# A change to a kernel

A Trainium2 kernel in raw Bass. Each change is traced through the code before it is run; then its result is given, and at the end why.

## The inputs

From the reference program:

~~~python
D_MODEL = 1024
BATCH = 1
SEQ = 512
DEPTH = 2
CHUNK = 64
N_MEM = 256
ROPE_THETA = 10000.0
LN_EPS = 1e-5
POOL_GROUPS = 4
POOL_GROUP_DIM = 128
POOL_WINDOWS = (2, 4, 8, 16)
POOL_WIDTH = POOL_GROUPS * POOL_GROUP_DIM
ATT_HEADS = 8
ATT_HEAD_DIM = 64
ATT_WIDTH = ATT_HEADS * ATT_HEAD_DIM
IDX_HEADS = 8
IDX_HEAD_DIM = 64
TOPK_MAX = 256
Q_BLOCK = 128
MEM_HEADS = 4
MEM_HEAD_DIM = 128
MEM_WIDTH = MEM_HEADS * MEM_HEAD_DIM
N_BRANCH = 3
BRANCH_WIDTH = 512
IN_WIDTHS = (POOL_WIDTH, ATT_WIDTH, ATT_WIDTH, ATT_WIDTH, IDX_HEADS * IDX_HEAD_DIM,
             IDX_HEAD_DIM, IDX_HEADS, MEM_WIDTH, N_BRANCH * D_MODEL)
D_IN = sum(IN_WIDTHS)
N_EXPERTS = 16
N_GROUPS = 4
EXPERTS_PER_GROUP = N_EXPERTS // N_GROUPS
TOP_K_EXPERTS = 2
GROUP_SCORE_TOPK = 2
D_EXPERT = 512
MOE_BLOCK = 128
DN_ALPHA = (2 * DEPTH) ** 0.25
DN_BETA = (8 * DEPTH) ** -0.25
DEPTH_2 = 1
D_MIX = D_MODEL
GDN_HEADS = 4
GDN_HEAD_DIM = 128
GDN_WIDTH = GDN_HEADS * GDN_HEAD_DIM
CONV_WIDTH = 5
def setup_inputs(seed=0):
    out = dict(first_inputs(seed))
    for name, value in second_inputs(seed + 1).items():
        if name != "x":
            out[name + "_2"] = value
    return out
def setup_inputs(seed=0):
    import zlib
    import numpy as np
    out = dict(_drawn_inputs(seed))
    spreads = {}
    factors = {'b_in': 2.771,
     'pool_scale': 7.681,
     'ffn1_norm_2': 6.005,
     'mix_norm_2': 4.627,
     'gdn_norm_w_2': 7.745,
     'q_norm_w_2': 8.0,
     'k_norm_w_2': 8.0,
     'rel_bias_2': 3.894,
     'ffn2_norm_2': 7.851}
    for name, (base, spread) in spreads.items():
        noise = np.random.default_rng([zlib.crc32(name.encode()), seed]).standard_normal(out[name].shape)
        drawn = base * np.exp(spread * noise) if base else spread * noise
        out[name] = jnp.asarray(drawn.astype(out[name].dtype))
    for name, factor in factors.items():
        out[name] = (out[name] * factor).astype(out[name].dtype)
    return out
~~~

## The kernel

This version passes the check below. Parts that the changes do not touch are left out, as marked.

~~~python
import concourse.bass as bass
import concourse.mybir as mybir
from contextlib import ExitStack
F32 = mybir.dt.float32
I32 = mybir.dt.int32
U32 = mybir.dt.uint32
ACT = mybir.ActivationFunctionType
ALU = mybir.AluOpType
AX = mybir.AxisListType
P = 128
S = 512
D = 1024
KC = D // P
NT = S // P
DEPTH = 2
N_MEM = 256
HEADS, HEAD_DIM = 8, 64
MEM_HEADS, MEM_DIM = 4, 128
N_SEL = 128
N_EXP, GROUPS, PER_GROUP = 16, 4, 4
D_EXP = 512
MOE_BLOCK = 64
COLS = P // MOE_BLOCK
N_BLK = (2 * S + N_EXP * (MOE_BLOCK - 1)) // MOE_BLOCK
N_TILE = (N_BLK + COLS - 1) // COLS
OUT_OF = N_BLK // 2
LAST = (N_BLK - 1) * MOE_BLOCK
assert N_BLK % 2 == 1 and N_TILE % 2 == 0
DN_ALPHA = (2 * DEPTH) ** 0.25
LN_EPS, EPS = 1e-5, 1e-6
D_FF = 2816
FC = D_FF // P
CH = 64
NCH = S // CH
GH = 4
UN = 2 * GH
LEVELS = 6
CONV = 5
BIG_NEG = -1e30
LOWEST = -3e38
SLOTS, PAIR = 3, 2 * KC * P
LAYER_PAIRS = 39
LAYER_USES = LAYER_PAIRS // SLOTS
TAIL_PAIRS = 87
assert LAYER_PAIRS % SLOTS == TAIL_PAIRS % SLOTS == 0
PIECES, UP_PIECES = 6, 4
SLOT = PIECES * PAIR
FW, DW = D_EXP // COLS, D // COLS
RELAY = KC * (D_EXP - FW)
assert RELAY == 4 * (D - DW)
G_POOL, G_Q, G_MQ, G_K, G_IQ, G_IK, G_V, G_IW, N_G = 0, 4, 8, 12, 16, 20, 21, 25, 26
MEM_GROUPS = 8
LIN_LAYER = MEM_GROUPS + N_G
ROT_GROUPS = [*range(G_IQ, G_IQ + 4), G_IK, *range(G_Q, G_Q + 4), *range(G_K, G_K + 4)]
N_ROT, ROT_IDX = len(ROT_GROUPS), 5
ORDER = [*range(G_IQ, G_IQ + 4), G_IK, G_IW, *range(G_Q, G_Q + 4), *range(G_K, G_K + 4), *range(G_POOL, G_POOL + 4),
         *range(G_V, G_V + 4), *range(G_MQ, G_MQ + 4)]
AT_MV, AT_IW, AT_SCORE, AT_ROT, AT_VT = 5, 7, {8: 1, 13: 2, 18: 3}, {12: 5, 17: 9}, 24
N_TOP = NT - 1
assert P <= N_SEL
H_Q, H_K, H_SQ, H_SK, H_V, H_Z, H_SV, H_AB, N_H = 0, 4, 8, 12, 16, 20, 24, 28, 30
CONV_GROUPS = [*range(H_Q, H_Q + 8), *range(H_V, H_V + 4)]
N_NORM = 16
ATT = HEADS + MEM_HEADS
def keys(b):
    return (b + 1) * P
LOGIT_BANKS = (0, 1, 6, 7)
OUT_BANKS = (0, 1, 6, 7, 2, 3, 4, 5)
TWO_PI = 6.283185307179586
PI_A, PI_B = 6.28125, 0.0019350051879882812
PI_C = TWO_PI - PI_A - PI_B
ROUND = 12582912.0
def two_blocks(nc, a, out):
    ctx = ExitStack()
    with ctx:
        def sb(name, cols, dt=F32, rows=P):
            return ctx.enter_context(nc.sbuf_tensor(name, [rows, cols], dt))
        def sem(name):
            return ctx.enter_context(nc.semaphore(name))
        cst = sb("cst", 6 * P)
        identity, ones, block_ones, rot, reverse, tri = (cst[:, c * P:(c + 1) * P] for c in range(6))
        cos_t, sin_t = sb("cos_t", S), sb("sin_t", S)
        streamed = sb("streamed", SLOTS * PAIR)
        ring = [streamed[:, s * PAIR:(s + 1) * PAIR] for s in range(SLOTS)]
        xT = sb("xT", KC * S)
        xtok = sb("xtok", NT * D)
        arena = sb("arena", 30 * S + 13312)
        big, sr = arena[:, 0:30 * S], arena[:, 30 * S:30 * S + 13312]
        am = sb("am", KC * S)
        lnw = sb("lnw", NT * S)
# ... lines 91 to 93 left out
        inv_freq, blk_iota = sb("inv_freq", 1), sb("blk_iota", N_BLK)
        before = sb("before", PER_GROUP * PER_GROUP)
        iw_tok = sb("iw_tok", NT * 8)
        top8 = sb("top8", 8)
# ... lines 98 to 113 left out
        pb = [ctx.enter_context(nc.psum_tensor(f"pb{i}", [P, S], F32)) for i in range(8)]
        xs_dram = nc.dram_tensor("xs_dram", (N_TILE * P, D), F32).ap()
        ys_dram = nc.dram_tensor("ys_dram", (N_BLK * MOE_BLOCK, D), F32).ap()
        rel_dram = nc.dram_tensor("rel_dram", (HEADS, P, 1024), F32)
        def grp(t, g, n=1, w=S):
            if isinstance(g, int):
                return t[:, g * w:(g + n) * w]
            return t[:, bass.ds(g * w, n * w)]
        def cut(ap, n):
            return ap.rearrange("p (g n) -> p g n", n=n)
        at = [0]
        def take(cols, rows=P):
            at[0] += cols
            assert at[0] <= 13312, at[0]
            return sr[0:rows, at[0] - cols:at[0]]
        adm = am[:, 0:NT * S]
        memT = am[:, NT * S:NT * S + KC * N_MEM]
        mk, mv, mvf = take(4 * N_MEM), take(2 * S), take(4 * N_MEM)
        at_idx = at[0]
        relu2 = [take(S) for _ in range(2)]
        score, work = take(S), take(S)
        lg = [take(S) for _ in range(4)]
        pT = [take(S) for _ in range(2)]
        tmp = [take(S) for _ in range(2)]
        pw_b = take(S)
        vtok = grp(big, N_G, 4)
        merged = grp(big, G_K, 8)
        ln_par = lnw[:, :]
        xs = [xT[:, s * D:(s + 1) * D] for s in range(2)]
        xsT = [xT[:, (2 + s) * D:(3 + s) * D] for s in range(2)]
        sil, hid, hT = (am[:, c * FW:(c + 1) * FW] for c in range(3))
        ysb = [am[:, 3 * FW + s * DW:3 * FW + (s + 1) * DW] for s in range(2)]
        assert 3 * FW + 2 * DW <= NT * S
        yg = [[arena[:, SLOT + (2 * t + k) * D:SLOT + (2 * t + k + 1) * D] for k in range(2)] for t in range(NT)]
        def piece(e, p):
            at = (0 if e % 2 else SLOT) + p * PAIR
            return arena[:, at:at + PAIR]
        assert at[0] == 2 * SLOT - 30 * S + S
        rt = take(1024)
        sel, sel_b, last_sel, last_b, last_selT = (take(S) for _ in range(5))
        w1_relay, w3_relay = streamed[:, 0:RELAY], streamed[:, RELAY:2 * RELAY]
        w2_relay = streamed[:, 2 * RELAY:3 * RELAY]
        rat = [0]
        def rtile(cols):
            rat[0] += cols
            return rt[:, rat[0] - cols:rat[0]]
        r_score, r_biased, r_rank, r_pick, r_t = (rtile(NT * N_EXP) for _ in range(5))
        r_one, r_u = [rtile(NT * N_EXP) for _ in range(2)], [rtile(NT * N_EXP) for _ in range(2)]
        r_gsum, r_grank, r_nblk, r_end = (rtile(N_EXP) for _ in range(4))
        r_cmp = [sel, sel_b]
        r_pre = rtile(NT * N_EXP)
        r_sum, r_dest, r_last, r_blk = rtile(NT), rtile(2 * NT), rtile(2 * NT), rtile(N_BLK)
        r_half, r_tab = rtile(N_BLK), rtile(3 * N_BLK + N_EXP)
        assert rat[0] <= 1024 and max(NT * GROUPS * PER_GROUP ** 2, N_BLK * N_EXP) <= S
        xns = [sr[:, 0:KC * S], xtok[:, :], xtok[:, :], xtok[:, :]]
        sq_sum = am[:, 0:S]
        primed = stat[:, 63:64]
        at[0] = HEADS * 896 + NT * S + 2 * S
        sgl = [take(S) for _ in range(3)]
        sq2 = [take(S) for _ in range(2)]
        rs = take(S)
        at[0] = 0
        hank = take(HEADS * 896)
        v2 = take(NT * S)
        rel_oh = v2[0:32, 0:1024]
        log_count = v2[0:HEADS, 1024:2047]
        rel_row = sr[0:HEADS, at[0]:at[0] + 1023]
        lg2 = [take(S) for _ in range(4)]
        pT2 = [take(S) for _ in range(2)]
        ctmp = [pT2[0], pT2[1]]
        nsq = lg2[0:2]
        nrm = am[:, :]
        at[0] = 0
        ks, qs, vs, eg, kbF = (take(UN * CH) for _ in range(5))
        qg = [take(UN * CH) for _ in range(2)]
        dg, db, dT, lT, lbT, Tm, Mm, Am = (take(GH * CH) for _ in range(8))
        inT = [take(GH * CH) for _ in range(2)]
        vB, resid, vn = (take(GH * P) for _ in range(3))
        kdec = [take(GH * P) for _ in range(2)]
        st = [take(UN * P) for _ in range(2)]
        LW = GH * CH
        msk = am[:, 0:(LEVELS + 1) * LW]
        cat = xtok[:, :]
        of, ob = cat[:, 0:4 * S], lnw[:, :]
        loaded, rope_loaded, mem_loaded, x_loaded = sem("constants_loaded"), sem("positions_loaded"), sem("memory_loaded"), sem("x_loaded")
# ... lines 199 to 222 left out
        last_picked, last_turned, last_copied = sem("last_block_picked"), sem("last_block_turned"), sem("last_block_copied")
        last_summed, last_added = sem("last_block_summed"), sem("last_block_added")
        xs_scattered = sem("xs_scattered")
        xs_loaded = [sem(f"xs_loaded{s}") for s in range(2)]
# ... lines 227 to 243 left out
        ab_tr, ab_ready, sp_ready, g_ready, gc_ready, gc_done = (
            sem(n) for n in ("ab_transposed", "ab_ready", "softplus_ready", "g_ready", "g_cumsum", "g_done"))
        g_staged, g_diag, g_rows, g_eg, g_diff, g_dexp = (sem("delta_" + n) for n in (
            "staged", "diagonals", "rows", "row_exps", "differences", "decays"))
        g_kv_used, g_mats = sem("delta_kv_used"), sem("delta_mats")
        g_a, g_am, g_up, g_tm = (sem("delta_" + n) for n in ("level_product", "level_copied", "level_update", "level_done"))
        g_r, g_rsub, g_vnm, g_vn, g_out, g_o, g_state = (sem("delta_" + n) for n in (
            "state_part", "residual", "new_values", "new_values_copied", "output", "output_copied", "state"))
        o_sum, o_sq, o_ss, o_var, o_std, o_done = (
            sem(n) for n in ("o_sum", "o_sq", "o_sumsq", "o_var", "o_std", "o_done"))
        out_stored = sem("out_stored")
        passed = sem("waits_passed")
        ROPE_CONSTS = [(work.bitcast(I32), a["positions"].partition_broadcast(P)), (inv_freq[:, :], a["inv_freq"])]
        CONSTS = [
            (cst[:, :], a["cst"]), (bias_p[:, :], a["bias_p"]),
            (pool_scale[:, :], a["pool_scale"]), (pool_rec[:, :], a["pool_rec"]), (bias_g[:, :], a["bias_g"]),
            (w_router[:, :], a["w_router"]), (r_bias[:, :], a["router_bias"].partition_broadcast(P)),
            (blk_iota[:, :], a["blk_iota"]), (before[:, :], a["before"]), (ln_T[:, :], a["ln_T"]), (normw[:, :], a["normw"]),
            (conv_w[:, :], a["conv_w"]), (gn_w[:, :], a["gn_w"]), (qk_w[:, :], a["qk_w"]),
            (rel_b[:, :], a["rel_b"]),
            (alog[:, :], a["a_log"].partition_broadcast(P)), (dtb[:, :], a["dt_bias"].partition_broadcast(P)),
            (gtri[:, :], a["gtri"]),
        ]
        N_CONST = 16 * len(CONSTS)
        def block_values(eng, b):
            off = eng.value_load(blk_tab[0:1, b:b + 1], min_val=0, max_val=SLOT)
            even = eng.value_load(blk_tab[0:1, N_BLK + b:N_BLK + b + 1], min_val=32, max_val=32 * N_EXP // 2)
            odd = eng.value_load(blk_tab[0:1, 2 * N_BLK + b:2 * N_BLK + b + 1], min_val=32, max_val=32 * N_EXP // 2)
            return off, even, odd
        def wait_expert(eng, l, values, m):
            for q in range(2):
                eng.wait_ge(expert_loaded[q][m], l * (16 * N_EXP) + values[1 + q])
                alone(eng)
        def alone(eng):
            eng.sem_inc(passed, 1)
        block = ctx.enter_context(nc.Block())
        @block.sync
        def _(sp):
            sp.dma_start(memT, a["memT"]).then_inc(mem_loaded, 16)
            with sp.Fori(0, DEPTH) as l:
                def stream(first, n):
                    with sp.Fori(first, first + n) as i:
                        for s in range(SLOTS):
                            sp.wait_ge(slot_free, l * LAYER_PAIRS + i * SLOTS + s + 1)
                            sp.dma_start(ring[s], a["w_layer"][bass.ds(l * LAYER_PAIRS + i * SLOTS + s, 1)]
                                         .rearrange("a p n -> p (a n)")).then_inc(w_loaded[s], 16)
                def load_up(e, p):
                    sp.dma_start(piece(e, p), a["w_moe"][bass.ds((l * N_EXP + e) * PIECES + p, 1)]
                                 .rearrange("a p n -> p (a n)")).then_inc(expert_loaded[e % 2][p // 2], 16)
# ... lines 293 to 332 left out
        def _(pool):
            zero = lnw[:, 0:D]
            nc.gpsimd.memset(zero, 0.0).then_inc(zero_ready, 1)
            pool.wait_ge(x_loaded, 16)
            pool.dma_start(xtok[:, :], a["xtok"]).then_inc(xtok_loaded, 16)
            pool.wait_ge(zero_ready, 1)
            with pool.Fori(0, N_TILE) as j:
                pool.dma_start(xs_dram[bass.ds(j * P, P), :], zero).then_inc(xs_zeroed, 16)
            pool.dma_start(ys_dram[LAST:LAST + MOE_BLOCK, :], zero[0:MOE_BLOCK, :]).then_inc(xs_zeroed, 16)
            pool.wait_ge(xs_zeroed, 16 * (N_TILE + 1))
            def scale_rows(m):
                pool.wait_ge(ln_loaded, 16 * (m + 1))
                alone(pool)
                for t in range(NT):
                    pool.wait_ge(xtr_ready, m * NT + t + 1)
                    alone(pool)
                    x = grp(xtok, t, 1, D)
                    nc.gpsimd.tensor_tensor(x, x, ln_par[:, 0:D], ALU.mult)
                    pool.drain()
                    last = nc.gpsimd.tensor_tensor(x, x, ln_par[:, D:2 * D], ALU.add)
                last.then_inc(tok_done, 1)
            with pool.Fori(0, DEPTH) as l:
# ... lines 355 to 359 left out
                def load_down(e, p):
                    pool.dma_start(piece(e, p), a["w_moe"][bass.ds((l * N_EXP + e) * PIECES + p, 1)]
                                   .rearrange("a p n -> p (a n)")).then_inc(expert_loaded[e % 2][p // 2], 16)
# ... lines 363 to 374 left out
                for k in range(2):
                    for t in range(NT):
                        pool.indirect_dma_start(
                            out=xs_dram, out_offset=bass.IndirectOffsetOnAxis(
                                ap=dest[:, k * NT + t:k * NT + t + 1].bitcast(U32), axis=0),
                            in_=grp(xtok, t, 1, D), in_offset=None).then_inc(xs_scattered, 16)
                pool.wait_ge(xs_scattered, l * 128 + 128)
                pool.dma_start(ln_par, a["ln_par"][bass.ds(2 * l + 1, 1), :].rearrange("a n -> (a n)").partition_broadcast(P)).then_inc(ln_loaded, 16)
# ... lines 383 to 397 left out
                for s in range(2):
                    pool.wait_ge(y_stored[s], 16 * COLS * OUT_OF * (l + 1) + 1)
                    alone(pool)
                for t in range(NT):
# ... lines 402 to 419 left out
        def _(pe):
            mm = nc.tensor.matmul
            def pair(j, l=None, i=0, per=1):
                base = DEPTH * LAYER_USES if l is None else l * LAYER_USES
                pe.wait_ge(w_loaded[j % SLOTS], (base + (j // SLOTS + 1) + i * per) * 16)
                return ring[j % SLOTS]
            def unit(w, u, k):
                return w[:, (u * KC + k) * P:(u * KC + k + 1) * P]
            def linear(w, u, rhs, n, bank, cols=S, norm=None):
                pe.wait_ge(lin_free, n + 1)
                for k in range(KC):
                    if norm is not None:
                        pe.wait_ge(xn_ready, norm * KC + k + 1)
                    last = mm(pb[bank][:, 0:cols], unit(w, u, k), rhs[:, k * cols:(k + 1) * cols],
                              start=(k == 0), stop=(k == KC - 1))
                    if k == 0 and u == 0:
                        last.then_inc(slot_free, 1)
                last.then_inc(lin_ready, 1)
            def transpose_tile(m, t):
                pe.wait_ge(normed, m * NT + t + 1)
                if t >= 2:
                    pe.wait_ge(xT_ready, m * KC + 2 * (t - 1) + 1)
                alone(pe)
                for k in range(KC):
                    last = nc.tensor.transpose(pb[2 * (t % 2) + k // 4][:, k % 4 * P:(k % 4 + 1) * P], xtok[:, t * D + k * P:t * D + (k + 1) * P], identity)
                last.then_inc(xtr_ready, 1)
# ... lines 446 to 478 left out
            with pe.Fori(0, DEPTH) as l:
# ... lines 480 to 486 left out
                def rotate(n):
                    if n >= 4:
                        pe.wait_ge(rot_used, l * N_ROT + n - 3)
                        alone(pe)
                    mm(pb[2 + n % 4][:], rot, grp(big, ROT_GROUPS[n]), start=True, stop=True).then_inc(rot_ready, 1)
# ... lines 492 to 545 left out
                def logits(x, bank):
                    b, h = divmod(x, ATT)
                    if h < HEADS:
                        r, c = 64 * (h % 2), h // 2 * S
                        return mm(bank[:, 0:keys(b)], big[r:r + 64, G_Q * S + c + b * P:G_Q * S + c + (b + 1) * P],
                                  big[r:r + 64, G_K * S + c:G_K * S + c + keys(b)], start=True, stop=True)
                    h -= HEADS
                    return mm(bank[:, 0:N_MEM], big[:, (G_MQ + h) * S + b * P:(G_MQ + h) * S + (b + 1) * P], mk[:, h * N_MEM:(h + 1) * N_MEM], start=True, stop=True)
# ... lines 554 to 569 left out
                with pe.Fori(0, 3) as n:
                    for q in range(2):
                        for d in range(4):
# ... lines 573 to 582 left out
                            if d % 2:
                                ub = 3 * (d // 2) + 2
                                w = pair(17 + 3 * q + ub // 2, l, n, 2)
                                for e in range(2):
                                    pe.wait_ge(br_free, c + e)
                                    for k in range(4):
                                        last = mm(pb[4 + e][:], unit(w, ub % 2, e * 4 + k), grp(big, n * 4 + k), start=(k == 0), stop=(k == 3))
                                        if k == 0 and e == 0 and ub % 2 == 0:
                                            last.then_inc(slot_free, 1)
                                    last.then_inc(br_ready, 1)
                def route_tile(t):
                    pe.wait_ge(xT_ready, 2 * l * KC + 2 * (t + 1) + 1)
                    alone(pe)
                    for k in range(KC):
                        last = mm(pb[4][:, t * N_EXP:(t + 1) * N_EXP], xT[:, k * S + t * P:k * S + (t + 1) * P],
                                  w_router[:, k * N_EXP:(k + 1) * N_EXP], start=(k == 0), stop=(k == KC - 1))
                    return last
                pe.wait_ge(merged_ready, (l + 1) * 24)
                for n in range(2):
                    for j in range(2):
                        w = pair(35 + 2 * n + j, l)
                        for x in range(4 * NT):
                            t, k = (x // 4, x % 4) if j else (x % NT, x // NT)
                            last = mm(pb[4 * n + t][:], merged[:, (4 * j + k) * S + t * P:(4 * j + k) * S + (t + 1) * P],
                                      w[:, k * S:(k + 1) * S], start=(j == 0 and k == 0), stop=(j == 1 and k == 3))
                            if x == 0:
                                last.then_inc(slot_free, 1)
                            if j == 1 and k == 3:
                                last.then_inc(mix_ready, 1)
                                if n == 1 and t >= 1:
                                    transpose_tile(2 * l, t - 1)
                                if n == 1 and t >= 2:
                                    route_tile(t - 2)
                transpose_tile(2 * l, NT - 1)
# ... lines 617 to 624 left out
                def transpose_xs(j):
                    if j <= 2:
                        pe.wait_ge(xs_first[j % 2], 16 * (l + 1))
                    else:
                        uses = N_TILE // 2 - 2 + j % 2
                        pe.wait_ge(xs_loaded[j % 2], 16 * (l * uses + (j - 1) // 2))
                    alone(pe)
                    for k in range(KC):
                        last = nc.tensor.transpose(pb[4 + k // 4][:, k % 4 * P:(k % 4 + 1) * P], xs[j % 2][:, k * P:(k + 1) * P], identity)
                    last.then_inc(xs_tr, 1)
                def up(b):
                    off = pe.value_load(blk_tab[0:1, b:b + 1], min_val=0, max_val=SLOT)
                    pe.wait_ge(xsT_ready, l * N_TILE + b // COLS + 1)
                    alone(pe)
                    for m, (relay, relayed) in enumerate(((w1_relay, w1_relayed), (w3_relay, w3_relayed))):
                        pe.wait_ge(relayed, l * N_BLK + b + 1)
                        alone(pe)
                        for k in range(KC):
                            for g in range(COLS):
                                r0 = g * MOE_BLOCK
                                rows = xsT[b // COLS % 2][:, k * P + b % COLS * MOE_BLOCK:k * P + (b % COLS + 1) * MOE_BLOCK]
                                w = arena[:, bass.ds(off + (m * KC + k) * D_EXP, FW)] if g == 0 else relay[:, (k * (COLS - 1) + g - 1) * FW:(k * (COLS - 1) + g) * FW]
                                last = mm(pb[m][r0:r0 + MOE_BLOCK, 0:FW], rows, w, start=(k == 0), stop=(k == KC - 1))
                        last.then_inc(up_ready, 1)
                    return off
                def turn(b):
                    pe.wait_ge(hid_ready, l * N_BLK + b + 1)
                    for c in range(FW // P):
                        last = nc.tensor.transpose(pb[6][:, c * P:(c + 1) * P], hid[:, c * P:(c + 1) * P], identity)
                    last.then_inc(ht_ready, 1)
                def down(b, off):
                    pe.wait_ge(hT_ready, l * N_BLK + b + 1)
                    alone(pe)
                    pe.wait_ge(y_copied, l * N_BLK + b + 1)
                    alone(pe)
                    pe.wait_ge(w2_relayed, l * N_BLK + b + 1)
                    alone(pe)
                    for k in range(4):
                        h0 = k % (FW // P) * P + k // (FW // P) * MOE_BLOCK
                        for g in range(COLS):
                            r0 = g * MOE_BLOCK
                            w = arena[:, bass.ds(off + UP_PIECES * PAIR + k * S, DW)] if g == 0 else w2_relay[:, (k * (COLS - 1) + g - 1) * DW:(k * (COLS - 1) + g) * DW]
                            last = mm(pb[2 + b % 2][r0:r0 + MOE_BLOCK, 0:DW], hT[:, h0:h0 + MOE_BLOCK], w, start=(k == 0), stop=(k == 3))
                    last.then_inc(y_ready, 1)
                pe.wait_ge(tok_done, 2 * l + 2)
                pe.wait_ge(sel_ready, l + 1)
                for c in range(KC):
                    for t in range(NT):
                        last = mm(pb[4 + c // 4][:, c % 4 * P:(c % 4 + 1) * P], xtok[:, t * D + c * P:t * D + (c + 1) * P],
                                  sel[:, t * P:(t + 1) * P], start=(t == 0), stop=(t == NT - 1))
                last.then_inc(xs_tr, 1)
                off = up(0)
                pe.wait_ge(last_picked, l + 1)
                for t in range(NT):
                    last = nc.tensor.transpose(pb[7][:, t * P:(t + 1) * P], last_sel[:, t * P:(t + 1) * P], identity)
                last.then_inc(last_turned, 1)
                turn(0)
                for b in range(1, N_BLK):
                    ahead = up(b)
                    if b % COLS == COLS - 1 and b // COLS + 1 < N_TILE:
                        transpose_xs(b // COLS + 1)
                    down(b - 1, off)
                    turn(b)
                    off = ahead
                down(N_BLK - 1, off)
                def last_tile(t):
                    if t >= 2:
                        pe.wait_ge(last_added, l * NT + t - 1)
                        alone(pe)
                    for g in range(COLS):
                        r0, c0 = g * MOE_BLOCK, g * DW
                        last = mm(pb[4 + 2 * (t % 2) + c0 // S][:, c0 % S:c0 % S + DW], last_selT[r0:r0 + MOE_BLOCK, t * P:(t + 1) * P],
                                  ysb[0][r0:r0 + MOE_BLOCK, :], start=True, stop=True)
                    last.then_inc(last_summed, 1)
                pe.wait_ge(last_copied, l + 1)
                pe.wait_ge(y_copied, (l + 1) * N_BLK + 2)
                for t in range(3):
                    last_tile(t)
                transpose_tile(2 * l + 1, 0)
                last_tile(3)
                for t in range(1, NT):
                    transpose_tile(2 * l + 1, t)
            def rms(m):
                pe.wait_ge(sq_summed, m + 1)
                mm(pb[7][:], ones, sq_sum, start=True, stop=True).then_inc(ss_ready, 1)
            def feed_forward(n, j0):
                xn = xns[2 * n]
                def half(w, f, s, first=False):
                    pe.wait_ge(ff_free, n * FC + f + 1)
                    for u in range(2):
                        for k in range(KC):
                            if first and u == 0:
                                pe.wait_ge(xn_ready, 2 * n * KC + k + 1)
                            last = mm(pb[3 * u + s][:], unit(w, u, k), xn[:, k * S:(k + 1) * S], start=(k == 0), stop=(k == KC - 1))
                            if u == 0 and k == 0:
                                last.then_inc(slot_free, 1)
                    last.then_inc(ff_ready, 1)
# ... lines 722 to 731 left out
                with pe.Fori(0, 4) as i:
                    for g in range(2):
                        d = n * KC + i * 2 + g
                        pe.wait_ge(dn_free, d + 1)
                        for c in range(FC):
                            u = 3 * g + c // KC
                            opens = c % KC == 0 and u % 2 == 0
                            if c == 0 or opens:
                                w = pair(j0 + FC + u // 2, None, i)
# ... lines 741 to 780 left out
            def logits2(x, bank):
                b, h = divmod(x, HEADS)
                r = 64 * (h % 2)
                return mm(bank[:], big[r:r + 64, (H_SQ + h // 2) * S + b * P:(H_SQ + h // 2) * S + (b + 1) * P],
                          big[r:r + 64, (H_SK + h // 2) * S:(H_SK + h // 2 + 1) * S], start=True, stop=True)
            def values2(x, pts):
                b, h = divmod(x, HEADS)
                if h == 0 and b >= 2:
                    pe.wait_ge(att_done, DEPTH * NT + b - 1)
                for t in range(NT):
                    both = [mm(pb[4 + b % 2][64 * u:64 * u + 64, h // 2 * P:(h // 2 + 1) * P], v2[:, t * S + (h + u) * 64:t * S + (h + u + 1) * 64],
                               pts[u][:, t * P:(t + 1) * P], start=(t == 0), stop=(t == NT - 1)) for u in range(2)]
                return both
            heads(A0, NT * HEADS, logits2, values2, lambda x: NT, lg2, pT2)
            pe.wait_ge(att_done, DEPTH * NT + NT)
            UNITS = [(r, h) for h in range(GH) for r in range(2)]
            def blk(t, r, h, w=CH, c0=0):
                return t[r * CH:(r + 1) * CH, c0 + h * w:c0 + (h + 1) * w]
            def u64(t, r, h):
                u = r * GH + h
                return t[:, u * CH:(u + 1) * CH]
            def u128(t, r, h):
                u = r * GH + h
                return t[:, u * P:(u + 1) * P]
            def turn_chunk(n):
                pe.wait_ge(g_staged, n + 1)
                alone(pe)
                for bank, t in ((2, ks), (3, vs)):
                    for r, h in UNITS:
                        mm(blk(pb[bank], r, h, P), u64(t, r, h), identity, start=True, stop=True)
            def chunk_products(n):
                pe.wait_ge(g_diag, n + 1)
                alone(pe)
                for c0, t in ((0, ks), (LW, qs)):
                    for r, h in UNITS:
                        mm(blk(pb[0], r, h, CH, c0), u64(ks, r, h), u64(t, r, h), start=True, stop=True)
                for bank, t in ((4, dg), (1, db)):
                    for r in range(2):
                        mm(pb[bank][:, r * LW:(r + 1) * LW], half_ones[:, r * P:(r + 1) * P], t, start=True, stop=True)
                mm(pb[5][:, 0:LW], block_ones, dg, start=True, stop=True)
                mm(pb[5][:, LW:2 * LW], block_ones, db, start=True, stop=True).then_inc(g_rows, 1)
# ... lines 822 to 891 left out
            def project(first, half, groups):
                for d in groups:
                    w = pair(49 + 2 * half + d // 4)
                    for k in range(4):
                        last = mm(pb[OUT_BANKS[d]][:], w[:, (d % 4 * 4 + k) * P:(d % 4 * 4 + k + 1) * P], grp(cat, 4 * (1 - half) + k),
                                  start=(first and k == 0), stop=(not first and k == 3))
                        if k == 0 and d % 4 == 0:
                            last.then_inc(slot_free, 1)
                    if not first:
                        last.then_inc(lin_ready, 1)
# ... lines 902 to 912 left out
        def _(act):
# ... lines 914 to 963 left out
            with act.Fori(0, DEPTH) as l:
# ... lines 965 to 1003 left out
                def result(x):
                    b, h = divmod(x, ATT)
                    if h in (HEADS - 1, ATT - 1):
                        act.wait_ge(pv_ready, l * NT * ATT + x + 1)
                        alone(act)
                        g, bank, done = (G_Q, 4, sparse_done) if h < HEADS else (G_MQ, 5, att_done)
                        fn(cut(grp(big, g, 4), S)[:, :, b * P:(b + 1) * P], cut(pb[bank][:], P), ACT.Copy).then_inc(done, 1)
# ... lines 1011 to 1022 left out
                def relay_w1(b):
                    values = block_values(act, b)
                    wait_expert(act, l, values, 0)
                    act.wait_ge(up_ready, 2 * (l * N_BLK + b) + 1)
                    alone(act)
                    fn(cut(w1_relay, D_EXP - FW), cut(arena[:, bass.ds(values[0], KC * D_EXP)], D_EXP)[:, :, FW:D_EXP], ACT.Copy).then_inc(w1_relayed, 1)
                def copy_xsT(j):
                    act.wait_ge(xs_tr, l * N_TILE + j + 1)
                    alone(act)
                    for k in range(2):
                        last = fn(xsT[j % 2][:, k * S:(k + 1) * S], pb[4 + k][:], ACT.Copy)
                    last.then_inc(xsT_ready, 1)
                def gate_half(b):
                    act.wait_ge(up_ready, 2 * (l * N_BLK + b) + 3)
                    alone(act)
                    fn(sil, pb[0][:, 0:FW], ACT.Silu).then_inc(sil_ready, 1)
                def copy_hT(b):
                    act.wait_ge(ht_ready, l * N_BLK + b + 1)
                    alone(act)
                    fn(hT, pb[6][:, 0:FW], ACT.Copy).then_inc(hT_ready, 1)
                def store_y(b):
                    act.wait_ge(y_copied, l * N_BLK + b + 3)
                    alone(act)
                    for g in range(COLS):
                        act.dma_start(ys_dram[b * MOE_BLOCK:(b + 1) * MOE_BLOCK, g * DW:(g + 1) * DW],
                                      ysb[b % 2][g * MOE_BLOCK:(g + 1) * MOE_BLOCK, :]).then_inc(y_stored[b % 2], 16)
                act.wait_ge(route_ready, l + 1)
                alone(act)
                relay_w1(0)
                copy_xsT(0)
                for b in range(N_BLK):
# ... lines 1054 to 1056 left out
                    if b == 0:
                        act.wait_ge(last_turned, l + 1)
                        fn(last_selT, pb[7][:], ACT.Copy).then_inc(last_copied, 1)
                    j = b // COLS + 1
                    if b % COLS == COLS - 1 and j < N_TILE:
# ... lines 1062 to 1068 left out
            def rms(m, source=None, n0=0):
                fn(primed, ones[:, 0:1], ACT.Sqrt)
                act.drain()
                for k in range(KC):
                    if source:
                        act.wait_ge(source, n0 + k + 1)
                    if k >= 3:
                        act.wait_ge(sq_used, m * (KC - 2) + k - 2)
                    fn(sq2[k % 2] if k else sq_sum, grp(xT, k), ACT.Square).then_inc(sq_ready, 1)
                act.wait_ge(rvar, m + 1)
                fn(rs, rs, ACT.Sqrt).then_inc(rstd, 1)
            def feed_forward(n):
                def half(f, s):
                    act.wait_ge(ff_ready, n * FC + f + 1)
                    fn(sgl[s], pb[s][:], ACT.Silu).then_inc(ff_silu, 1)
                with act.Fori(0, FC // 3) as i:
                    for s in range(3):
                        half(i * 3 + s, s)
                half(FC - 1, 0)
# ... lines 1088 to 1122 left out
            def result2(x):
                b, h = divmod(x, HEADS)
                if h == HEADS - 1:
                    act.wait_ge(pv_ready, A0 + x + 1)
                    fn(cut(cat[:, 4 * S:8 * S], S)[:, :, b * P:(b + 1) * P], cut(pb[4 + b % 2][:], P), ACT.Copy).then_inc(att_done, 1)
            heads(A0, NT * HEADS, lambda x: S, lg2, pT2, result2)
            def back(n):
                return (NCH - 1) * CH - n * CH
            def place(n, r):
                at = n * CH if r == 0 else back(n)
                return slice(at, at + CH) if isinstance(at, int) else bass.ds(at, CH)
            def stage(n):
                for dst, g in ((ks, H_K), (qs, H_Q), (vs, H_V)):
                    for r in range(2):
                        last = fn(cut(dst, CH)[:, r * GH:(r + 1) * GH, :], cut(grp(big, g, 4), S)[:, :, place(n, r)], ACT.Copy)
                last.then_inc(g_staged, 1)
            def exps(n, par):
                act.wait_ge(g_rows, n + 1)
                alone(act)
                fn(eg, pb[4][:], ACT.Exp)
                fn(gl[:, 0:GH].unsqueeze(2), cut(pb[4][:], CH)[:, 0:GH, CH - 1:CH], ACT.Copy)
                fn(gl[:, GH:UN].unsqueeze(2), cut(pb[4][:], CH)[:, GH:UN, 0:1], ACT.Copy)
                act.drain()
                fn(egl[par][:, :], gl[:, :], ACT.Exp).then_inc(g_eg, 1)
            def decays(n):
                act.wait_ge(g_diff, n + 1)
                alone(act)
                fn(dT, dT, ACT.Exp)
                fn(dfac[:, :], dfac[:, :], ACT.Exp).then_inc(g_dexp, 1)
# ... lines 1152 to 1193 left out
        def _(dve):
# ... lines 1195 to 1211 left out
            def row_stats(t, c):
                v.bn_stats(ln_st[:, t * 12 + c * 6:t * 12 + (c + 1) * 6], xtok[:, t * D + c * S:t * D + (c + 1) * S])
            def row_norm(m, t):
                dve.drain()
                v.bn_aggr(ln_mv[:, 2 * t:2 * t + 2], ln_st[:, t * 12:(t + 1) * 12])
                dve.drain()
                r = ln_mv[:, 8 + t:9 + t]
                v.tensor_scalar(r, ln_mv[:, 2 * t + 1:2 * t + 2], LN_EPS, None, ALU.add).then_inc(var_ready, 1)
                dve.wait_ge(std_ready, m * NT + t + 1)
                alone(dve)
                v.reciprocal(r, ln_mv[:, 12 + t:13 + t])
                dve.drain()
                v.tensor_scalar(ln_mv[:, 16 + t:17 + t], ln_mv[:, 2 * t:2 * t + 1], r, -1.0, ALU.mult, ALU.mult).then_inc(shift_ready, 1)
            def last_half(m):
                t = NT - 1
                dve.wait_ge(xtr_ready, m * NT + NT)
                alone(dve)
                for k in range(KC // 2, KC):
                    last = v.tensor_scalar(xT[:, k * S + t * P:k * S + (t + 1) * P], pb[2 * (t % 2) + k // 4][:, k % 4 * P:(k % 4 + 1) * P],
                                           ln_T[:, bass.ds(m * 2 * KC + k, 1)], ln_T[:, bass.ds(m * 2 * KC + KC + k, 1)], ALU.mult, ALU.add)
                last.then_inc(xT_rest, 1)
# ... lines 1233 to 1257 left out
            with dve.Fori(0, DEPTH) as l:
                def rotate(n):
                    dve.wait_ge(rot_ready, l * N_ROT + n + 1)
                    alone(dve)
                    x = grp(big, ROT_GROUPS[n])
                    v.tensor_tensor(tmp[0], pb[2 + n % 4][:], sin_t[:, :], ALU.mult)
                    v.tensor_tensor(tmp[1], x, cos_t[:, :], ALU.mult)
                    dve.drain()
                    v.tensor_tensor(x, tmp[0], tmp[1], ALU.add).then_inc(rot_used, 1)
                    dve.drain()
# ... lines 1268 to 1313 left out
                def prepare(x, low):
                    b, h = divmod(x, ATT)
                    bank = pb[LOGIT_BANKS[x % 4]]
                    if h < HEADS:
                        w = keys(b)
                        return v.tensor_tensor_reduce(out=lg[x % 4][:, 0:w], in0=bank[:, 0:w], in1=adm[:, b * S:b * S + w], scale=-HEAD_DIM ** -0.5,
                                                      scalar=-LOWEST, op0=ALU.add, op1=ALU.min, accum_out=low)
                    return v.tensor_scalar(lg[x % 4][:, 0:N_MEM], bank[:, 0:N_MEM], -MEM_DIM ** -0.5, None, ALU.mult, ALU.min, accum_out=low)
# ... lines 1322 to 1433 left out
                dve.drain()
                v.tensor_scalar(c_odd, c_odd, 32.0, 32.0, ALU.mult, ALU.max)
                dve.drain()
                v.tensor_copy(blk_tab[:, :], r_tab).then_inc(route_ready, 1)
                n3 = [P, NT, P]
                for k in range(2):
                    v.tensor_tensor(cut(sel_b if k else sel, P), pb[7][:, 0:P].unsqueeze(1).to_broadcast(n3),
                                    r_dest[:, k * NT:(k + 1) * NT].unsqueeze(2).to_broadcast(n3), ALU.is_equal)
                dve.drain()
                v.tensor_tensor(sel, sel, sel_b, ALU.add).then_inc(sel_ready, 1)
                def relay_w3(b):
                    values = block_values(dve, b)
                    wait_expert(dve, l, values, 1)
                    dve.wait_ge(up_ready, 2 * (l * N_BLK + b) + 2)
                    alone(dve)
                    v.tensor_copy(cut(w3_relay, D_EXP - FW), cut(arena[:, bass.ds(values[0] + 2 * PAIR, KC * D_EXP)], D_EXP)[:, :, FW:D_EXP]).then_inc(w3_relayed, 1)
                    return values
# ... lines 1451 to 1466 left out
                dve.drain()
                n4 = [P, NT, COLS, MOE_BLOCK]
                picked = [t.rearrange("p (t g r) -> p t g r", g=COLS, r=MOE_BLOCK) for t in (last_sel, last_b)]
                over = lambda t, k: t[:, k * NT:(k + 1) * NT].unsqueeze(2).unsqueeze(3).to_broadcast(n4)
                for k in range(2):
                    v.tensor_tensor(picked[k], pb[7][:, 0:MOE_BLOCK].unsqueeze(1).unsqueeze(1).to_broadcast(n4), over(r_last, k), ALU.is_equal)
                dve.drain()
                for k in range(2):
# ... lines 1475 to 1481 left out
                def relay_w2(b, values):
                    wait_expert(dve, l, values, 2)
                    dve.wait_ge(y_ready, l * N_BLK + b + 1)
                    alone(dve)
                    src, out = values[0] + UP_PIECES * PAIR, cut(w2_relay, D - DW)
                    for n in range(2):
                        lo, hi = max(DW, n * S), (n + 1) * S
                        if hi > lo:
                            last = v.tensor_copy(out[:, :, lo - DW:hi - DW], cut(arena[:, bass.ds(src + n * PAIR, PAIR)], S)[:, :, lo - n * S:hi - n * S])
                    last.then_inc(w2_relayed, 1)
                def hidden(b):
                    dve.wait_ge(up_ready, 2 * (l * N_BLK + b) + 4)
                    alone(dve)
                    dve.wait_ge(sil_ready, l * N_BLK + b + 1)
                    alone(dve)
                    v.tensor_tensor(hid, pb[1][:, 0:FW], sil, ALU.mult).then_inc(hid_ready, 1)
                def copy_y(b):
                    dve.wait_ge(y_ready, l * N_BLK + b + 2)
                    alone(dve)
                    dve.wait_ge(y_stored[b % 2], 16 * COLS * (l * OUT_OF + b // 2) + 1)
                    alone(dve)
                    v.tensor_copy(ysb[b % 2], pb[2 + b % 2][:, 0:DW]).then_inc(y_copied, 1)
                def scale_residual():
                    dve.wait_ge(tok_done, 2 * l + 2)
                    alone(dve)
                    dve.wait_ge(xs_scattered, l * 128 + 128)
                    alone(dve)
                    for t in range(NT):
                        x = grp(xtok, t, 1, D)
                        v.tensor_scalar(x, x, DN_ALPHA, None, ALU.mult)
                for b in range(N_BLK):
                    hidden(b)
                    if b == 0:
                        dve.wait_ge(last_turned, l + 1)
                        alone(dve)
                    ahead = relay_w3(b + 1) if b + 1 < N_BLK else None
                    if b >= 1:
                        copy_y(b - 1)
                    relay_w2(b, values)
                    values = ahead
                    if b == 4:
                        scale_residual()
                def add_gathered(t):
                    dve.wait_ge(y_back[t], 32 * l + 32)
                    x = grp(xtok, t, 1, D)
                    for k in range(2):
                        v.scalar_tensor_tensor(out=x, in0=yg[t][k], scalar=gate2[:, k * NT + t:k * NT + t + 1], in1=x, op0=ALU.mult, op1=ALU.add)
                        dve.drain()
                for t in range(2):
                    add_gathered(t)
                copy_y(N_BLK - 1)
                for t in range(2, NT):
                    add_gathered(t)
                for t in range(NT):
                    dve.wait_ge(last_summed, l * NT + t + 1)
                    alone(dve)
                    for c in range(2):
                        x = xtok[:, t * D + c * S:t * D + (c + 1) * S]
                        last = v.tensor_tensor(x, x, pb[4 + 2 * (t % 2) + c][:], ALU.add)
                    last.then_inc(last_added, 1)
                    dve.drain()
                    for c in range(2):
                        row_stats(t, c)
                    row_norm(2 * l + 1, t)
                last_half(2 * l + 1)
            def add_square(m, k):
                if k:
                    dve.wait_ge(sq_ready, m * KC + k + 1)
                    dve.drain()
                    v.tensor_tensor(sq_sum, sq_sum, sq2[k % 2], ALU.add).then_inc(sq_summed if k == KC - 1 else sq_used, 1)
            def rms(m):
                dve.wait_ge(ss_ready, m + 1)
                v.tensor_scalar(rs, pb[7][:], 1.0 / D, EPS, ALU.mult, ALU.add).then_inc(rvar, 1)
                dve.wait_ge(rstd, m + 1)
                v.reciprocal(rs, rs)
                dve.drain()
                for k in range(KC):
                    v.scalar_tensor_tensor(out=grp(xns[m], k), in0=grp(xT, k), scalar=normw[:, m * KC + k:m * KC + k + 1], in1=rs, op0=ALU.mult, op1=ALU.mult).then_inc(xn_ready, 1)
            def feed_forward(n):
                def half(f, s):
                    dve.wait_ge(ff_silu, n * FC + f + 1)
                    v.tensor_tensor(grp(big, f), pb[3 + s][:], sgl[s], ALU.mult).then_inc(ff_free, 1)
                with dve.Fori(0, FC // 3) as i:
# ... lines 1565 to 1587 left out
            def convolve(g):
# ... lines 1589 to 1595 left out
                for j in (0, 1, 3, 4):
                    o = j - CONV // 2
                    lo, hi = max(0, -o), S - max(0, o)
                    dve.drain()
                    last = v.scalar_tensor_tensor(out=y[:, lo:hi], in0=x[:, lo + o:hi + o], scalar=wc(j), in1=y[:, lo:hi], op0=ALU.mult, op1=ALU.add)
# ... lines 1601 to 1638 left out
            dve.drain()
            v.tensor_tensor(cut(ga[:, :], UN), av[:, :, 0:UN], av[:, :, UN:16], ALU.max).then_inc(ab_ready, 1)
            dve.wait_ge(sp_ready, 1)
            v.scalar_tensor_tensor(out=cut(ga[:, :], UN), in0=av[:, :, 0:UN], scalar=0.0, in1=cut(ga[:, :], UN), op0=ALU.max, op1=ALU.add)
            v.tensor_scalar(alog[:, :], alog[:, :], -1.0, None, ALU.mult)
            dve.drain()
# ... lines 1645 to 1655 left out
            def prepare2(x, low):
                b, h = divmod(x, HEADS)
                at = h * 896 + (NT - 1 - b) * P
                return v.tensor_tensor_reduce(out=lg2[x % 4], in0=pb[LOGIT_BANKS[x % 4]][:], in1=hank[:, at:at + S], scale=-1.0, scalar=-LOWEST,
                                              op0=ALU.add, op1=ALU.min, accum_out=low)
# ... lines 1661 to 1666 left out
            def ident(heads):
                return id_pair[:, :].unsqueeze(1).to_broadcast([P, heads, CH])
            def over(t, n, w=GH):
                return t.unsqueeze(2).to_broadcast([P, w, n])
            def diagonals(n):
                v.tensor_copy(gs[:, :], gg[:, bass.ds(n * GH, GH)])
                v.tensor_copy(bs[:, :], gbeta[:, bass.ds(n * GH, GH)])
                dve.drain()
                v.tensor_tensor(cut(dg, CH), ident(GH), over(gs[:, :], CH), ALU.mult)
                v.tensor_tensor(cut(db, CH), ident(GH), over(bs[:, :], CH), ALU.mult).then_inc(g_diag, 1)
            def prepare_chunk(n, par, first):
# ... lines 1678 to 1707 left out
                v.tensor_tensor(cut(Mm, CH), ident(GH), cut(lbT, CH), ALU.subtract).then_inc(g_mats, 1)
            def half(t, g, c0=0):
                return t[:, c0 + g * LW // 2:c0 + (g + 1) * LW // 2]
            def first_level(n):
                for g in range(2):
                    dve.wait_ge(g_up, n * LEVELS * 2 + g + 1)
                    alone(dve)
                    v.tensor_tensor(cut(half(Tm, g), CH), ident(GH // 2), cut(half(pb[4 + g], g), CH), ALU.subtract)
                    v.tensor_tensor(half(lbT, g), half(lT, g), half(msk, g, LW), ALU.mult).then_inc(g_tm, 1)
# ... lines 1717 to 1778 left out
def _bucket(rel):
    import math
    import numpy as np
    nb, far = 16, 1024
    exact = nb // 2
    n = np.abs(rel)
    large = exact + (np.log(np.maximum(n, 1) / exact) / math.log(far / exact) * (nb - exact)).astype(np.int32)
    return (rel > 0).astype(np.int32) * nb + np.where(n < exact, n, np.minimum(large, nb - 1))
def _constants():
# ... lines 1788 to 1803 left out
    both = lambda m: np.concatenate([np.tile(m, GH), np.tile(m.T, GH)], 0)
# ... lines 1805 to 1819 left out
    def by_feature(m):
        return m.T.reshape(-1, P, m.shape[0]).transpose(1, 0, 2).reshape(P, -1)
    def unit(w):
        return w.reshape(-1, P, w.shape[1]).transpose(1, 0, 2).reshape(P, -1)
    def units(w):
        return [unit(w[:, g * P:(g + 1) * P]) for g in range(w.shape[1] // P)]
    def pairs(us):
        return [cat(us[j:j + 2], 1) for j in range(0, len(us), 2)]
    def wide(w, n, j):
        return unit(w[j * 512:(j + 1) * 512, n * 512:(n + 1) * 512])
    cuts = np.cumsum([512, 512, 512, 512, 512, 64, 8, 512])
    def in_columns(w):
        pool, q, k, v, iq, ik, iw, mq, gates = np.split(w, cuts, axis=-1)
        return cat([pool, q, mq, k, iq, ik, ik, v] + [iw] * 16, -1), gates
# ... lines 1834 to 1859 left out
    def ffn(g, u, d):
        up = [m for pair in zip(units(g), units(u)) for m in pair]
        down = [m for w in units(d) for m in np.split(cat([w, gap], 1), 3, axis=1)]
        return pairs(up) + pairs(down)
# ... lines 1864 to 1882 left out
def kernel(**inputs):
# ... lines 1884 to 1889 left out
    aps = {k: nc.dram_tensor(f"in_{k}", v.shape, mybir.dt.from_np(v.dtype), kind="ExternalInput").ap() for k, v in arrays.items()}
    out = nc.dram_tensor("out", (P, KC * S), F32, kind="ExternalOutput").ap()
# ... lines 1892 to 1896 left out
~~~

## The check

Each version is built for the chip and then run in the instruction-level simulator with its race detector on. The run must end, and the outputs must be finite and agree with the reference within bounds. A version can fail by a data race, a semaphore race, a deadlock, NaN or inf, wrong values, a read of memory that it has not written, or a refusal by the build. The simulator fills memory that was never written with NaN and refuses most reads of bytes that still belong to an earlier tile. The race detector takes semaphore waits and drains, with what follows from them, as order. Queue order serves between TensorE's matmuls and transposes, except in the row-tile case below; on another engine it does not order a compute instruction's write after an earlier compute instruction's read, whatever the distance. It also counts as data races, when nothing orders them, two engines on one PSUM bank and 32-partition quadrant, reads included; two matmuls from different row tiles of one tiling mode into one bank and quadrant; and two Pool instructions in which different Q7 cores both read or both write the same 16 partitions, the cores being counted from each operand's start partition. A wait on an engine's compute instruction covers its earlier compute instructions. Most reads of SBUF or PSUM bytes last written under another tensor's name are refused, padding included.

## Change 1, to the kernel above

~~~diff
--- before.py
+++ after.py
@@ -19,7 +19,7 @@
 N_SEL = 128
 N_EXP, GROUPS, PER_GROUP = 16, 4, 4
 D_EXP = 512
-MOE_BLOCK = 64
+MOE_BLOCK = 32
 COLS = P // MOE_BLOCK
 N_BLK = (2 * S + N_EXP * (MOE_BLOCK - 1)) // MOE_BLOCK
 N_TILE = (N_BLK + COLS - 1) // COLS
@@ -152,7 +152,7 @@
         rt = take(1024)
         sel, sel_b, last_sel, last_b, last_selT = (take(S) for _ in range(5))
         w1_relay, w3_relay = streamed[:, 0:RELAY], streamed[:, RELAY:2 * RELAY]
-        w2_relay = streamed[:, 2 * RELAY:3 * RELAY]
+        w2_relay = sr[:, 13312 - S - RELAY:13312 - S]
         rat = [0]
         def rtile(cols):
             rat[0] += cols
@@ -160,11 +160,11 @@
         r_score, r_biased, r_rank, r_pick, r_t = (rtile(NT * N_EXP) for _ in range(5))
         r_one, r_u = [rtile(NT * N_EXP) for _ in range(2)], [rtile(NT * N_EXP) for _ in range(2)]
         r_gsum, r_grank, r_nblk, r_end = (rtile(N_EXP) for _ in range(4))
-        r_cmp = [sel, sel_b]
+        r_cmp = [sel, sr[:, at[0] - 4 * S:at[0] - 2 * S]]
         r_pre = rtile(NT * N_EXP)
         r_sum, r_dest, r_last, r_blk = rtile(NT), rtile(2 * NT), rtile(2 * NT), rtile(N_BLK)
         r_half, r_tab = rtile(N_BLK), rtile(3 * N_BLK + N_EXP)
-        assert rat[0] <= 1024 and max(NT * GROUPS * PER_GROUP ** 2, N_BLK * N_EXP) <= S
+        assert rat[0] <= 1024 and max(NT * GROUPS * PER_GROUP ** 2, N_BLK * N_EXP // 2) <= S
         xns = [sr[:, 0:KC * S], xtok[:, :], xtok[:, :], xtok[:, :]]
         sq_sum = am[:, 0:S]
         primed = stat[:, 63:64]
@@ -265,6 +265,8 @@
             (gtri[:, :], a["gtri"]),
         ]
         N_CONST = 16 * len(CONSTS)
+        def last_sums(t, g):
+            return pb[4 + (t * COLS + g) % 4][:, 0:DW]
         def block_values(eng, b):
             off = eng.value_load(blk_tab[0:1, b:b + 1], min_val=0, max_val=SLOT)
             even = eng.value_load(blk_tab[0:1, N_BLK + b:N_BLK + b + 1], min_val=32, max_val=32 * N_EXP // 2)
@@ -688,12 +690,12 @@
                     off = ahead
                 down(N_BLK - 1, off)
                 def last_tile(t):
-                    if t >= 2:
-                        pe.wait_ge(last_added, l * NT + t - 1)
+                    if t >= 4 // COLS:
+                        pe.wait_ge(last_added, l * NT + t - 4 // COLS + 1)
                         alone(pe)
                     for g in range(COLS):
-                        r0, c0 = g * MOE_BLOCK, g * DW
-                        last = mm(pb[4 + 2 * (t % 2) + c0 // S][:, c0 % S:c0 % S + DW], last_selT[r0:r0 + MOE_BLOCK, t * P:(t + 1) * P],
+                        r0 = g * MOE_BLOCK
+                        last = mm(last_sums(t, g), last_selT[r0:r0 + MOE_BLOCK, t * P:(t + 1) * P],
                                   ysb[0][r0:r0 + MOE_BLOCK, :], start=True, stop=True)
                     last.then_inc(last_summed, 1)
                 pe.wait_ge(last_copied, l + 1)
@@ -1535,9 +1537,9 @@
                 for t in range(NT):
                     dve.wait_ge(last_summed, l * NT + t + 1)
                     alone(dve)
-                    for c in range(2):
-                        x = xtok[:, t * D + c * S:t * D + (c + 1) * S]
-                        last = v.tensor_tensor(x, x, pb[4 + 2 * (t % 2) + c][:], ALU.add)
+                    for g in range(COLS):
+                        x = xtok[:, t * D + g * DW:t * D + (g + 1) * DW]
+                        last = v.tensor_tensor(x, x, last_sums(t, g), ALU.add)
                     last.then_inc(last_added, 1)
                     dve.drain()
                     for c in range(2):
~~~

### Trace

1. The diff, hunk by hunk.
   - `MOE_BLOCK = 32`: changes COLS, N_BLK, N_TILE, OUT_OF, LAST, FW, DW, RELAY and every expert matmul shape.
   - `w2_relay` moves from `streamed` to `sr[:, 13312 - S - RELAY:13312 - S]`.
   - `r_cmp[1]` becomes a 1024-column view of `sr`, and the assert halves the block term.
   - `last_sums(t, g)` is new: bank 4 + (t*COLS+g)%4, columns 0:DW.
   - `last_tile` (PE): new wait on `last_added`, new destinations.
   - The DVE final add: COLS pieces of DW columns instead of two of S.

2. Constants. COLS = 4. N_BLK = (1024 + 16*31)//32 = 1520//32 = 47, odd. N_TILE = 50//4 = 12, even. OUT_OF = 23, LAST = 1472, FW = 128, DW = 256. RELAY = 8*384 = 3072 and 4*768 = 3072, so that assert holds. The sum of ceil(count/32) over 16 experts is at most 47, so the block count suffices. `3 * FW + 2 * DW` = 896 <= 2048. Routing tiles: 320 + 256 + 64 + 64 + 4 + 8 + 8 + 47 + 47 + 157 = 975 <= 1024. The other assert takes max(256, 376) <= 512. All build-time asserts hold.

3. SBUF. `blk_iota` grows by 16 columns, and a block table of three entries per block grows by 48: about 256 bytes. The full total cannot be formed from the printed allocations, and growth is small.

4. Places in `sr`. The takes reach 9728 at `pw_b`. Then rt is 9728:10752, sel 10752:11264, sel_b 11264:11776, last_sel 11776:12288, last_b 12288:12800, last_selT 12800:13312. The new `w2_relay` is 9728:12800: it covers rt, sel, sel_b, last_sel and last_b, but stops at last_selT, which `last_tile` still needs. Expert pieces end at arena 24576, which is sr 9216, so no piece load touches it. `yg` ends at arena 20480.

5. Are the covered buffers dead at `relay_w2(0)`? At b = 0 the DVE runs `hidden(0)`, then `dve.wait_ge(last_turned, l + 1)`, then `relay_w3(1)`, then `relay_w2(0)`. PE increments `last_turned` on the final transpose of last_sel, after its matmuls that read `sel`, so both reads are covered. PE had waited for `last_picked`, which comes from the picking code (partly left out), so the DVE's own reads of rt and last_b up to that increment are ordered by that round trip, not by queue position. `blk_tab`, `dest` and `gate2` are not rtiles, so later readers do not use rt. The new write is ordered on what is printed.

6. Reuse of `w2_relay` by block: `relay_w2(b)` waits for `y_ready >= l*47 + b + 1`. `copy_y(b)` waits for one more, for down(b), so the former means down(b-1). Middle trip b = 20: down(19) has finished before the overwrite. After b = 46, the next layer's routing writes rt only after `copy_y(46)`, whose wait covers down(46). In the tail, `sq2` at 11776:12800 and `rel_row` at 9216:10239 overlap; the squares follow the last transposes, which PE issues after down(46). `rel_row`'s writer is left out; its companions in v2 (7168:9216) overlap the expert pieces, so it was already kept outside the MoE phase. The bytes stay under the name `arena`.

7. `w1_relay` is now streamed 0:3072 and `w3_relay` 3072:6144, crossing ring slots. First writes: ACT waits for `route_ready`, which follows `route_tile(3)`, issued after every matmul of pairs 35 to 38; those waited for `w_loaded`. So all three slots are loaded and read. For the next stream, the SP guard is left out. The w3 bytes that now reach slot 2 are read by up(46), earlier on PE than the down(46) that slot 2 had to outlast; the w1 bytes in slot 1 are read before w3's. Nothing printed makes the guard weaker.

8. Relay indices. w1: `cut(..., D_EXP)[:, :, 128:512]` into 384-wide rows; PE reads (k*3+g-1)*128. w2: n = 0 gives lo 256, hi 512 into out 0:256; n = 1 gives 512:1024 into out 256:768. PE reads (k*3+g-1)*256. Both agree. The n = 0 copy is newly active; it lacks its own increment, but the one on `last` covers it, and `wait_expert(..., 2)` covers both down pieces.

9. `up(b)`: outputs at partitions 0, 32, 64, 96, K = 128, M = 32, N = 128. The Trainium skill allows tile positions at each of those starts. Four groups are open in one bank, each `start` in its own quadrant; the skill's TensorE/PSUM account clears bits per bank and quadrant, so they do not disturb one another. `turn` makes one transpose. `down` has FW//P = 1, so h0 = 32k, which is hidden chunk k in hT. The values are right. Only column tiles vary, not row tiles.

10. Tiles. Transposes occur at b = 3, 7, ..., 43 for j = 1..11, giving 12 `xs_tr` per layer. up(4) waits for `xsT_ready` 2, which ACT supplies from its b = 3 trip. For j = 11, uses = 5 and the wait is 5 loads; for j = 10, uses = 4 and the wait is 4. The xs loader is left out. xsT[j%2] is overwritten only after the blocks of tile j-2 have run on PE.

11. Stores. Blocks 0..45 are stored, 23 per parity, 4*16 = 64 each. `copy_y(46)` waits for 64*(23l+23)+1 on parity 0, and Pool waits for the same product. Block 46 stays in ysb[0]. The zeroed rows are 1472:1504, the whole of ys_dram's end.

12. `r_cmp[1]`. At that line `at[0]` = 13312, so the view is 11264:13312-1024 = 12288: sel_b plus last_sel. 47*16 = 752 fits 1024. `r_cmp[0]` is still 512 wide; which use takes which index is in left-out lines, so it is not settled. last_sel is rewritten later, after `dve.drain()`. Picking uses p (t g r) with 4*32 = 128, matching the transposes.

13. `last_tile`. g = 0..3 use K = 32 row tiles at 0, 32, 64, 96. Could two row tiles meet in a bank? (t*4+g)%4 = g, so bank 4+g belongs to row tile g only. Earlier users: bank 7 copy (`last_copied`), bank 6 (`hT_ready`), banks 4 and 5 (`xsT_ready`): all waited for by PE. Columns 0:256 fit one bank.

14. Bank reuse: t >= 1 waits for `last_added >= 4l + t`. t = 1 needs add 0, t = 3 needs add 2. The DVE add reads `last_sums(t, g)` for four 256-column pieces covering all of D, and the increment sits on g = 3, so the earlier reads are covered. `dve.drain()` precedes `row_stats`.

15. Does the tighter wait close a cycle? last_tile(2) needs add 1, which follows row_norm(0) and its `std_ready` from ACT. transpose_tile(·, 0) follows last_tile(2) and needs only `normed` for row 0. last_tile(3) needs add 2, after row_norm(1). If ACT were to empty tile 0 before std(1), it would need transpose 0, which stands before last_tile(3) on PE. If it emptied tile 1 before std(2), transpose 1 needs last_tile(3), then add 2, then only std(1). No cycle appears.

16. Weighing. No certain fault was found. The riskiest new access is `relay_w2(0)` writing over rt, sel and last_sel; the `last_turned` wait closes it for PE's reads of sel and last_sel. What remains is unseen: the `r_cmp` uses, the SP slot guard and constants that depend on the block size. The forecast is that the version passes.

Verdict before the run: it passes the check (chance of passing: 77 in 100).

### Result

The version passed the check. It also gave the right result on a Trainium2 chip.

## Why change 1 passed

A near version failed with a data race:

~~~text
PsumBankConflict: PSUM bank conflict (core 0): DVE READ(pb4) and the earlier PE WRITE(pb4) both use PSUM bank 4, partitions 0-31, and nothing orders them: the earlier instruction is PE instruction #4968 and engine DVE is only synchronized with PE instructions through #4967.
Prior Instruction I-14192 :  PE Matmult out=[dt.float32@pb4_set+256:[[512, 128], [1, 256]]] in=[dt.float32@am_set+384:[[4096, 32], [1, 256]], dt.float32@arena_set+28288:[[28672, 32], [1, 128]]] start_tensor_calc=True stop_tensor_calc=True tile_size=(32, 128) tile_position=(0, 0) 
[cut]
~~~

From that version to this one:

~~~diff
--- before.py
+++ after.py
@@ -267,6 +267,5 @@
         N_CONST = 16 * len(CONSTS)
         def last_sums(t, g):
-            i = t % 2 * COLS + g
-            return pb[4 + i % 4][:, i // 4 * DW:(i // 4 + 1) * DW]
+            return pb[4 + (t * COLS + g) % 4][:, 0:DW]
         def block_values(eng, b):
             off = eng.value_load(blk_tab[0:1, b:b + 1], min_val=0, max_val=SLOT)
@@ -692,6 +691,6 @@
                 down(N_BLK - 1, off)
                 def last_tile(t):
-                    if t >= 2:
-                        pe.wait_ge(last_added, l * NT + t - 1)
+                    if t >= 4 // COLS:
+                        pe.wait_ge(last_added, l * NT + t - 4 // COLS + 1)
                         alone(pe)
                     for g in range(COLS):
~~~

The tight place is the four PSUM banks that carry the last block's sums. With `COLS` = 4, one token tile fills banks 4 to 7: `(t * COLS + g) % 4` is g, so bank 4+g only ever takes row tile g at `[:, 0:DW]`. Every tile therefore reuses the banks that DVE is adding from. `pe.wait_ge(last_added, l * NT + t - 4 // COLS + 1)`, applied from t = 1, holds tile t's matmuls until DVE has added tile t-1.

The near version placed odd tiles in columns 256:512 of the same banks and waited only from t = 2. Its message names a PE write to `pb4_set+256` with `tile_position=(0, 0)`. The operand at `arena_set+28288` is `last_selT` (15360 + 12800) plus 128, so this is t = 1, g = 0. DVE, released by tile 0's `last_summed`, was reading `pb4`: most likely its first add of tile 0, whose instruction the message does not print. The columns are disjoint, but bank and quadrant are the same.

The deciding rule is in both the message and the Trainium skill's PSUM page: two engines on one bank and 32-partition quadrant need an order whatever the columns, and the hardware raises an error instead of arbitrating. The near version on a chip is not run.

The trace in hindsight. The forecast was right. Steps 13 and 14 decided it: step 13 gives each row tile its own bank, and step 14 recounts the wait as `last_added >= 4l + t` from t = 1. Step 15 then shows that the earlier wait closes no cycle with `row_norm`. Steps 5, 6, 7, 10 and 12 leaned partly on left-out lines: the picking code, a writer, a slot guard, a loader and the index uses. The pass settles those doubts for the simulator. The chip run adds a right result there, without proving each order separately.

To carry over. When smaller blocks make one tile's sums fill all the PSUM banks in use, recount which earlier tile each bank held and make the writer wait for its reader. Moving to other columns of the same bank does not separate two engines.
